# A change to a kernel

A Trainium2 kernel in raw Bass. Each change is traced through the code before it is run; then its result is given, and at the end why.

## The inputs

From the reference program:

~~~python
D_MODEL = 1024
BATCH = 1
SEQ = 256
DEPTH = 2
CHUNK = 64
Q_BLOCK = 128
LN_EPS = 1e-5
SB_HEADS = 8
SB_HEAD_DIM = 64
SB_WIDTH = SB_HEADS * SB_HEAD_DIM
RET_HEADS = 4
RET_HEAD_DIM = 128
RET_WIDTH = RET_HEADS * RET_HEAD_DIM
EVEN_IN = 3 * SB_WIDTH + 4 * RET_WIDTH
EVEN_MIX = SB_WIDTH + RET_WIDTH
DIFF_HEADS = 8
DIFF_HEAD_DIM = 64
DIFF_V_DIM = 2 * DIFF_HEAD_DIM
DIFF_QK = DIFF_HEADS * 2 * DIFF_HEAD_DIM
DIFF_VW = DIFF_HEADS * DIFF_V_DIM
ODD_IN = 2 * DIFF_QK + DIFF_VW
N_GROUPS = 4
EXPERTS_PER_GROUP = 8
N_EXPERTS = N_GROUPS * EXPERTS_PER_GROUP
TOP_K = 2
EXPERT_FF = 512
MOE_BLOCK = 128
N_EVEN = (DEPTH + 1) // 2
N_ODD = DEPTH // 2
GRID_W = 64
CTX_LEN = 256
N_MIXERS = 4
EPS = 1e-6
ROPE_THETA = 10000.0
NEG_INF = -1e30
HEAD_DIM = 64
D_FF = -(-(8 * D_MODEL) // (3 * 256)) * 256
SWA_HEADS = D_MODEL // HEAD_DIM
SWA_KV_HEADS = 4
SWA_WINDOW = 128
NA_HEADS = D_MODEL // HEAD_DIM
NA_KH = 8
NA_KW = 16
NA_QCB = 16
NA_SLAB = 2 * NA_KW
MLA_HEADS = 16
MLA_NOPE = 64
def setup_inputs(seed=0):
    out = dict(first_inputs(seed))
    for name, value in second_inputs(seed + 1).items():
        if name != "x":
            out[name + "_2"] = value
    return out
def setup_inputs(seed=0):
    import zlib
    import numpy as np
    out = dict(_drawn_inputs(seed))
    spreads = {}
    factors = {'b_ada': 2.813,
     'ret_gn_g': 8.0,
     'lambda_q1': 3.441,
     'lambda_k1': 5.108,
     'lambda_q2': 3.379,
     'lambda_k2': 4.735,
     'diff_subln_g': 8.0,
     'moe_b_group': 8.0,
     'moe_b_router': 5.877,
     'b_ada_2': 4.385,
     'g_mix_2': 8.0,
     'g_ffn_2': 2.67,
     'swa_g_q_2': 8.0,
     'swa_g_k_2': 8.0,
     'swa_sink_2': 8.0,
     'na_g_q_2': 8.0,
     'na_g_k_2': 8.0,
     'na_rpb_2': 8.0}
    for name, (base, spread) in spreads.items():
        noise = np.random.default_rng([zlib.crc32(name.encode()), seed]).standard_normal(out[name].shape)
        drawn = base * np.exp(spread * noise) if base else spread * noise
        out[name] = __import__('jax').numpy.asarray(drawn.astype(out[name].dtype))
    for name, factor in factors.items():
        out[name] = (out[name] * factor).astype(out[name].dtype)
    return out
~~~

## The kernel

This version passes the check below. Parts that the changes do not touch are left out, as marked.

~~~python
from contextlib import ExitStack
import numpy as np
import concourse.bass as bass
from concourse import mybir
F32 = mybir.dt.float32
I32 = mybir.dt.int32
ALU = mybir.AluOpType
ACT = mybir.ActivationFunctionType
AX_X = mybir.AxisListType.X
P = 128
D = 1024
KT = D // P
S = 256
# ... lines 14 to 20 left out
D_FF = 2816
FFT = D_FF // P
# ... lines 23 to 37 left out
PASSES = tuple(len(v) for v in PASS_RANKS)
# ... lines 39 to 54 left out
CONST = {}
_at = 0
for _name, _w in (("ident", P), ("ones", P), ("blk64", P), ("rot", P), ("before", P),
                  ("quad", 224), ("swap", P), ("iota", P), ("sbmask", 384), ("namask", 64),
                  ("thresh", 8), ("gthresh", 2 * MAX_GROUPS), ("rev", 2 * N_EXPERTS), ("rstep", 2 * 8),
                  ("rcoef", 2 * 16), ("halfcol", 2), ("one", 1), ("eps_ln", 1),
                  ("eps_rms", 1), ("pid", 1)):
    CONST[_name] = (_at, _at + _w)
    _at += _w
CONST_W = _at
X_BANKS, CTX_BANKS, ALL_BANKS = (0, 1, 2, 3, 4), (5, 6, 7), tuple(range(8))
CHUNKS = -(-FFT // 4)
# ... lines 67 to 73 stand in the diff
    steps = [("sq", 0), ("rms", 0)]
    steps += [("q", i) for i in range(8)] + [("k", 0), ("k", 1), ("v", 0), ("v", 1)]
    steps += [("nrm", 0), ("nrm", 1), ("swap", 0)] + [("nrm", j) for j in range(2, 5)]
    steps += [("head", n) for n in range(HQ + 5)]
    steps += [("out", i) for i in range(8)] + [("sq", 1), ("rms", 1)]
    for c in range(CHUNKS):
        n = range(4 * c, min(4 * c + 4, FFT))
        steps += [("gate", i) for i in n] + [("up", i) for i in n] + [("down", 4 * c + j) for j in range(4)]
# ... lines 82 to 86 left out
COLS = {}
# ... lines 88 to 160 left out
def build(nc, a, out):
    ctx = ExitStack()
    with ctx:
        def sb(name, shape, dt=F32):
            return ctx.enter_context(nc.sbuf_tensor(name, shape, dt))
        def sem(name):
            return ctx.enter_context(nc.semaphore(name))
# ... lines 168 to 174 left out
        mod = sb("mod", [P, 4, 48, 2])
# ... lines 176 to 179 left out
        tiny = sb("tiny", [P, 96])
# ... lines 181 to 185 left out
        bank = [ctx.enter_context(nc.psum_tensor(f"bank{i}", [P, 512], F32)) for i in range(8)]
        def K(name):
            lo, hi = CONST[name]
            return const[:, lo:hi]
        def C(name, i=0, n=None):
            lo, hi = COLS[name]
# ... lines 192 to 194 left out
        after = first[:, 1920:2048]
# ... lines 196 to 199 left out
        both = lambda t, k: t[:, :, k, :]
        def W(lo, *dims):
            n = int(np.prod(dims))
            v = work[:, lo:lo + n]
            if len(dims) == 1:
                return v
            names = "abcd"[:len(dims)]
            return v.rearrange(f"p ({' '.join(names)}) -> p {' '.join(names)}", **dict(zip(names, dims)))
        def X(lo, *dims):
            n = int(np.prod(dims))
            v = scratch[:, lo:lo + n]
            if len(dims) == 1:
                return v
            names = "abcd"[:len(dims)]
            return v.rearrange(f"p ({' '.join(names)}) -> p {' '.join(names)}", **dict(zip(names, dims)))
# ... lines 215 to 241 left out
        ysb = W(6656, D)
# ... lines 243 to 251 left out
        kx, kxs = W(2048, 2, S), W(2560, 2, S)
        wv = W(3072, 2, S)
        rope = work[:, 10240:11264]
        nq = W(0, 8, S)
# ... lines 256 to 269 stand in the diff
        hc = res[:, 1]
        uc = X(2048, KT, S)
        cq = u[:, 1]
        ck, cks, cv = ckv[:, 0:2], ckv[:, 2:4], ckv[:, 4:6]
        cz = [X(0, 512), X(512, 512), W(11520, 512), cq[:, 0:2].rearrange("p a s -> p (a s)")]
        cpT = X(1024, 2, 2, S)
# ... lines 276 to 278 left out
        def csq(j, k):
            if j == 0:
                return W(11264 + S * k, S) if k < 4 else X(3072 + S * (k - 4), S)
            return X(S * k, S)
        def cnsq(j):
            return X(512 * (j % 2), 512)
# ... lines 285 to 294 left out
        bank_of, nth, ahead = [], [], []
# ... lines 296 to 307 left out
        def new_load(src, rel):
            r = state["n"] % RING
            per_pos[r] += 1
            loads.append((r, per_pos[r], src, rel))
            state["n"] += 1
        def job(name, tiles, sources=(), release=None):
# ... lines 314 to 329 left out
        dot_at, dot_nth, down_at = {}, {}, {}
# ... lines 331 to 376 left out
                        ctx_tile("S", i)
# ... lines 378 to 389 left out
        def expert_jobs(l):
            moe_banks.append([last_in[b] for b in X_BANKS])
            for i, ranks in enumerate(PASS_RANKS[l]):
                ctx_jobs(l, i, "g")
                for ph in range(6):
                    phase_at[l, i, ph] = len(loads)
                    for rank in ranks:
                        new_load((l, rank, ph), ("phase", 6 * i + ph + 1))
# ... lines 398 to 403 left out
        def winograd_jobs(name, g, sources):
# ... lines 405 to 407 left out
            for b in (x0, x0, x0, x0, y0, z0, z0):
                new_tile(b)
            for src in sources:
                new_load(src, ("tile", state["t"] - 1))
# ... lines 412 to 422 stand in the diff
        job("spread0", 2)
        ada_jobs(0, 0, 2)
        dot_jobs(0, 4, 8)
        job("adafin0a", 1)
# ... lines 427 to 509 left out
        for L in (2, 3):
# ... lines 511 to 564 left out
        def PT(name, product):
            return tile0[name] + W_TILES.index(product)
# ... lines 567 to 573 left out
        filled = [sem(f"bank{i}_filled") for i in range(8)]
        moved = [sem(f"bank{i}_moved") for i in range(8)]
        loaded = [sem(f"slot{i}_loaded") for i in range(RING)]
        mloaded = [[sem(f"moe{l}_slot{i}_loaded") for i in range(RING)] for l in range(2)]
        down_used = sem("down_slot_used")
# ... lines 579 to 607 left out
        for l in range(2):
            moe.append({n: sem(f"moe{l}_{n}") for n in (
                "selected", "gathered", "xg_by_act", "xg_by_dve", "phase", "silu", "hidden", "turned", "turned_out",
                "y_by_act", "y_by_dve", "spread_ready", "scattered", "summed", "step")})
        chain_v, chain_a = sem("dve_step"), sem("act_step")
        chain_adac = sem("modulation_sums_turned")
        res_ready = sem("residual_complete")
        nsq_done = sem("head_squares_ready")
        wroute_in = sem("router_weights_loaded")
# ... lines 617 to 622 stand in the diff
            "head_squares", "head_normed", "second_key_squares", "second_key_normed"))
        c_z, c_e, c_p = sem("ctx_maxima"), sem("ctx_exponentials"), sem("ctx_probabilities")
        def is_filled(eng, t):
            eng.wait_ge(filled[bank_of[t]], nth[t])
        def is_moved(eng, t):
            eng.wait_ge(moved[bank_of[t]], nth[t])
        def T(name, i=0):
            return tile0[name] + i
        def B(t):
            return bank[bank_of[t]]
        block = ctx.enter_context(nc.Block())
        @block.sync
        def _(sp):
            def expert_load(l, e, ph, r, landed):
# ... lines 637 to 643 left out
                sp.dma_start(dst, src).then_inc(landed, 16)
            def expert_id(at):
                return sp.value_load(info[0:1, at], min_val=1, max_val=N_EXPERTS)
            def left_over(l):
                m = moe[l]
                sp.wait_ge(info_done, 2 * l + 2)
                more = sp.value_load(info[0:1, 0:1], min_val=1, max_val=MAX_GROUPS)
                with sp.Fori(0, more) as i:
                    e = [expert_id(bass.ds(1 + RANKED + GRP * i + j, 1)) for j in range(GRP)]
                    for ph in range(6):
                        freed, first = 6 * PASSES[l] + ph - 2, 1
# ... lines 655 to 660 left out
                        if ph < 3 and first < freed:
                            sp.wait_ge(m["phase"], 6 * i + first + (freed - first) * ((i + 7) >> 3))
                        else:
                            sp.wait_ge(m["phase"], 6 * i + (max(first, freed) if ph < 3 else freed))
# ... lines 665 to 670 left out
            for n, (r, count, src, _) in enumerate(loads):
# ... lines 672 to 674 left out
                if behind:
                    l = behind[0]
                    sp.wait_ge(moe[l]["phase"], more * 6 + (6 * PASSES[l] - 2 + (n - moe_end[l]) // GRP))
                elif n >= RING:
# ... lines 679 to 681 left out
                    elif kind == "context":
                        is_filled(sp, clast[v])
                    elif kind == "dots":
                        sp.wait_ge(dots_done, v)
                    elif kind == "phase":
                        sp.wait_ge(moe[loads[n - RING][2][0]]["phase"], v)
                    else:
                        sp.wait_ge(down_used, v)
                if isinstance(src, tuple):
                    l, rank, ph = src
                    if n == phase_at[l, 1 if l == 0 else 0, 0]:
                        sp.wait_ge(info_done, 2 * l + 1)
                    if l == 0 and rank < GRP:
                        held[rank] = FIXED[rank]
                    elif ph == 0:
                        held[rank] = expert_id(slice(1 + rank, 2 + rank))
                    expert_load(l, held[rank], ph, r, loaded[r])
# ... lines 699 to 707 stand in the diff
                if ahead[t] is not None:
                    is_moved(pe, ahead[t])
                return B(t)
            def mm(o, l, r, start=True, stop=True):
                return pe.matmul(o, l, r, start=start, stop=stop, skip_group_check=True)
            def slot(n):
                r, count, src, _ = loads[n]
                pe.wait_ge(loaded[r], 16 * count)
                return ring[:, r, :].rearrange("p (k n) -> p k n", n=src.shape[2])
            def panel_slots(name):
                n = slot0[name]
                s0, s1 = slot(n), slot(n + 1)
                return lambda k: (s0, s1)[k // 4][:, k % 4]
            def ada(L, g0, g1):
                pe.wait_ge(condrep_done, 1)
                for g in range(g0, g1):
# ... lines 724 to 729 left out
                    r.then_inc(filled[bank_of[t]], 1)
            def ada_sums(L, part):
# ... lines 732 to 735 left out
                lo = CONST["quad"][0]
# ... lines 737 to 739 left out
                r.then_inc(filled[bank_of[t]], 1)
            def project(name, rhs, width, tiles=4, first_tile=0, w=None):
                w = w or panel_slots(name)
                for i in range(tiles):
# ... lines 744 to 747 left out
                    r.then_inc(filled[bank_of[t]], 1)
            def project_tokens(name, streams, c0, c1, first_tile=0, w=None):
                w = w or panel_slots(name)
                i = 0
                for s in range(streams):
                    for tb in range(2):
# ... lines 754 to 759 left out
                        r.then_inc(filled[bank_of[t]], 1)
            def one_tile(t, calls):
# ... lines 762 to 764 left out
                r.then_inc(filled[bank_of[t]], 1)
            def ln_sums(name, n_sq):
# ... lines 767 to 777 left out
                r.then_inc(filled[bank_of[t]], 1)
# ... lines 779 to 786 left out
                def rhs(k):
                    if k not in seen:
                        if k < U_DVE:
                            pe.wait_ge(u_dve, U_DVE * n + k + 1)
                        else:
                            pe.wait_ge(u_act, (KT - U_DVE) * n + k - U_DVE + 1)
                        seen.add(k)
                    return u[:, 0, k]
# ... lines 795 to 814 left out
            def ctx(*point):
                for kind, i in points[point]:
                    if kind == "rms":
# ... lines 818 to 821 left out
                        r.then_inc(filled[bank_of[ctile[kind, i]]], 1)
# ... lines 823 to 836 left out
                    elif kind == "head":
# ... lines 838 to 846 left out
                            one_tile(ctile["S", i], lambda o: [
                                (o[:, S * b:S * b + S], cq[at, i // 2, P * b:P * b + P], keys) for b in range(2)])
# ... lines 849 to 856 left out
                        if 3 <= i < HQ + 3:
# ... lines 858 to 865 left out
                            r.then_inc(filled[bank_of[t]], 1)
# ... lines 867 to 898 left out
            def square_sums(t, n_sq, width, squares):
# ... lines 900 to 903 left out
                r.then_inc(filled[bank_of[t]], 1)
# ... lines 905 to 995 left out
            def odd():
# ... lines 997 to 1012 left out
                for n in range(DIFF_HEADS + 3):
# ... lines 1014 to 1021 left out
                    if 2 <= n < DIFF_HEADS + 2:
# ... lines 1023 to 1029 left out
                        r.then_inc(filled[bank_of[t]], 1)
# ... lines 1031 to 1058 left out
            def routing(l):
# ... lines 1060 to 1069 left out
                r.then_inc(filled[bank_of[t]], 1)
                for i in range(4):
# ... lines 1072 to 1076 left out
                    r.then_inc(filled[bank_of[t]], 1)
# ... lines 1078 to 1089 left out
                for i in range(2):
# ... lines 1091 to 1096 left out
                    r.then_inc(filled[bank_of[t]], 1)
            def experts(l):
# ... lines 1099 to 1101 left out
                def one_pass(i, experts, slot_of, ctx):
# ... lines 1103 to 1124 left out
                    pe.wait_ge(m["hidden"], i + 1)
# ... lines 1126 to 1171 left out
                def rhs(k):
                    if k not in seen:
                        pe.wait_ge(u_act, base + k + 1)
                        seen.add(k)
                    return u[:, 0, k]
# ... lines 1177 to 1184 left out
            def attention(L):
                for n in range(HQ + 4):
                    if n < HQ:
                        tiles = [T(f"aS{L}.{n}", d) for d in range(2)]
                        for t in tiles:
                            open_tile(t)
                        for far in range(2):
                            for d in range(2):
# ... lines 1193 to 1202 left out
                                if far:
                                    r.then_inc(filled[bank_of[tiles[d]]], 1)
                    if 2 <= n < HQ + 2:
                        v = n - 2
                        for d in range(2):
# ... lines 1208 to 1213 left out
                            r.then_inc(filled[bank_of[t]], 1)
# ... lines 1215 to 1233 left out
            def ffn(L):
                ru = u_in(U_N[L][1])
                lo, hi = slice(0, P), slice(P, S)
                def sums_ready(at, n):
                    pe.wait_ge(wsum_done, SUMS_AT[L] + 4 * at + W_SUMS[n])
                def tokens_ready(at, n):
                    pe.wait_ge(tsum_done, TOKENS_AT[L] + 4 * at + T_SUMS[n])
                def product(g, name, w, rhs):
                    t = PT(f"gu{L}.{g}", name)
                    o = open_tile(t)
                    fresh = name in ("p1", "p2", "p7")
                    for m in range(2):
                        for k in range(4):
                            r = mm(o[:, P * m:P * m + P], w(k)[:, P * m:P * m + P], rhs(k), fresh and m + k == 0, k == 3)
                    r.then_inc(filled[bank_of[t]], 1)
                def half(g, i):
                    s = slot(slot0[f"gu{L}.{g}"] + i)
                    return lambda k, c: s[:, k, 2 * P * c:2 * P * c + 2 * P]
                def early(g):
                    w = half(g, 0)
                    product(g, "p1", lambda k: w(k, 0), lambda k: ru(k)[:, lo])
                def p2(g):
                    w = half(g, 1)
                    product(g, "p2", lambda k: w(k, 0), lambda k: ru(4 + k)[:, lo])
                def p7(g):
                    sums_ready(g, "s3")
                    tokens_ready(0, "t3")
                    w = half(g, 0)
                    product(g, "p7", lambda k: w(k, 1), lambda k: u[:, 0, k, hi])
# ... lines 1263 to 1274 stand in the diff
                    product(g, "p4", lambda k: w(k, 1), lambda k: usum[:, 2, k])
                for g in range(GU_PANELS + 1):
                    if g < GU_PANELS:
                        early(g)
                    if g:
                        p5(g - 1)
                    if g < GU_PANELS:
                        p2(g)
                    if g:
                        p3(g - 1)
                    if g < GU_PANELS:
                        p7(g)
                    if g:
# ... lines 1288 to 1318 stand in the diff
                    ctx("rms2a")
                ru = u_in(U_N[L][0])
                if L == 2:
                    for g in range(3):
# ... lines 1323 to 1385 left out
        def _(act):
# ... lines 1387 to 1389 left out
            def deviation(tile, o, width, n, eps):
                is_filled(act, tile)
                f(o, B(tile)[:, 0:width], ACT.Sqrt, scale=1.0 / n, bias=K(eps)).then_inc(moved[bank_of[tile]], 1)
            def layer_norm(name, which, L):
                for k in range(KT):
                    cnt["cent"] += 1
                    act.wait_ge(cent_done, cnt["cent"])
                    f(X(S * k, S), x[:, k], ACT.Square).then_inc(sq_act, 1)
# ... lines 1398 to 1403 left out
            def modulate(L, half):
# ... lines 1405 to 1407 left out
                for k in range(U_DVE, KT):
                    f(u[:, 0, k], x[:, k], ACT.Identity, scale=mod[:, L, 24 * half + 8 + k, 0:1],
                      bias=mod[:, L, 24 * half + k, 0:1]).then_inc(u_act, 1)
# ... lines 1411 to 1414 left out
            def copy_tile(t, o, width, func=ACT.Copy, **kw):
                is_filled(act, t)
                f(o, B(t)[:, 0:width], func, **kw).then_inc(moved[bank_of[t]], 1)
            def ctx(*point):
                for kind, i in points[point]:
# ... lines 1420 to 1426 left out
                                is_moved(act, ctile["down", 4 * (CHUNKS - 1) + k // 2])
                            f(csq(i, k), hc[:, k], ACT.Square).then_inc(c_sq, 1)
                    elif kind == "rms":
# ... lines 1430 to 1432 left out
                        for k in range(KT):
                            act.wait_ge(c_cent, KT * i + k + 1)
                            f(uc[:, k], uc[:, k], ACT.Identity, bias=mod[:, L, 24 * half + k, 1:2]).then_inc(c_u, 1)
# ... lines 1436 to 1458 left out
                    elif kind == "head":
                        if i < HQ:
                            act.wait_ge(c_z, i + 1)
                            sm = tiny[:, 16 + 16 * (i % 4):32 + 16 * (i % 4)]
                            t = ctile["S", i]
# ... lines 1464 to 1470 left out
                            r.then_inc(moved[bank_of[t]], 1)
# ... lines 1472 to 1479 left out
                            is_filled(act, ctile["down", i - 1])
# ... lines 1481 to 1500 left out
            def pad_heads(t, o0, o1_):
                is_filled(act, t)
                f(o0, B(t)[:, 0:S], ACT.Identity, scale=K("halfcol")[:, 0:1])
                f(o1_, B(t)[:, 0:S], ACT.Identity, scale=K("halfcol")[:, 1:2]).then_inc(moved[bank_of[t]], 1)
            def even():
# ... lines 1506 to 1510 left out
                for b in range(2):
# ... lines 1512 to 1514 left out
                    f(sb_l, sb_l, ACT.Ln, bias=K("one")).then_inc(sb_e, 1)
# ... lines 1516 to 1564 left out
            def experts(l):
# ... lines 1566 to 1578 left out
                def one_pass(i, ctx):
                    act.wait_ge(m["gathered"], 2 * i + 1)
                    for k in range(4):
                        f(xg[:, k], bank[0][:, P * k:P * k + P], ACT.Identity, scale=mod[:, l, 32 + k, 0:1],
                          bias=mod[:, l, 24 + k, 0:1]).then_inc(m["xg_by_act"], 1)
# ... lines 1584 to 1607 left out
            def rms(L, half, name):
# ... lines 1609 to 1611 left out
                for k in range(KT):
                    if half == 1:
                        is_moved(act, T(f"out{L}.{k // 4}", k % 4))
                    elif L == 3:
                        act.wait_ge(x_done, k + 1)
# ... lines 1617 to 1619 left out
                for k in range(KT):
                    cnt["cent"] += 1
                    act.wait_ge(cent_done, cnt["cent"])
                    f(u[:, 0, k], u[:, 0, k], ACT.Identity, bias=mod[:, L, 24 * half + k, 0:1]).then_inc(u_act, 1)
# ... lines 1624 to 1657 left out
            def attention(L):
                def exps(q):
# ... lines 1660 to 1664 left out
                    f(z[:, S:2 * S], B(tS)[:, S:2 * S], ACT.Exp, bias=sm[:, 4:5],
                      accum_out=sm[:, 6:7]).then_inc(moved[bank_of[tS]], 1)
# ... lines 1667 to 1681 left out
            def ffn(L):
                def pair_of(t):
                    return B(t)[:, 0:S].rearrange("p (a n) -> p a n", a=2)
                def keep(g, name, i):
                    t = PT(f"gu{L}.{g}", name)
                    is_filled(act, t)
                    f(kept[g % 2][:, i], pair_of(t), ACT.Copy).then_inc(moved[bank_of[t]], 1)
                for g in range(GU_PANELS + 1):
# ... lines 1690 to 1695 left out
                    if g:
# ... lines 1697 to 1699 left out
                        f(hidden[:, 2 * g - 2:2 * g, P:S], pair_of(t), ACT.Silu).then_inc(moved[bank_of[t]], 1)
# ... lines 1701 to 1709 left out
                f(first_product, B(t)[:, :], ACT.Copy).then_inc(moved[bank_of[t]], 1)
# ... lines 1711 to 1742 left out
        def _(dve):
            cnt = {"chain": 0, "cent": 0, "x": 0, "u": 0, "xs": 0}
            def step(ins):
                cnt["chain"] += 1
                ins.then_inc(chain_v, 1)
                dve.wait_ge(chain_v, cnt["chain"])
            tt, ts, stt = dve.tensor_tensor, dve.tensor_scalar, dve.scalar_tensor_tensor
            def ada(L, g0, g1):
                for g in range(g0, g1):
# ... lines 1752 to 1755 left out
                    dve.transpose(adaT[:, :], B(t)[:, :]).then_inc(moved[bank_of[t]], 1)
# ... lines 1757 to 1761 left out
            def ada_sums(L, part):
# ... lines 1763 to 1766 left out
                tt(mod[:, L, a0:a1], B(t)[:, 0:2 * (a1 - a0)].rearrange("p (a c) -> p a c", c=2), bias,
                   ALU.add).then_inc(moved[bank_of[t]], 1)
# ... lines 1769 to 1771 left out
            def spread(n, at):
                step(tt(spread_in[n].rearrange("p (k m) -> p k m", m=P), ident.unsqueeze(1).broadcast_to([P, KT, P]),
                        cond[:, at:at + KT].unsqueeze(2).broadcast_to([P, KT, P]), ALU.mult))
                dve.tensor_copy(tiny[:, 90:91], tiny[:, 91:92]).then_inc(spread_done, 1)
# ... lines 1776 to 1789 left out
            def dots_ready(L, part):
                dve.wait_ge(dots_done, dot_nth[L, 7 if part == "a" else 23])
# ... lines 1792 to 1842 left out
                            t = ctile["S", i]
# ... lines 1844 to 1864 left out
                                is_moved(dve, ctile["down", i - 4])
# ... lines 1866 to 1892 left out
            def add_mixer(L):
                cnt["xs"] += 1
                dve.wait_ge(xs_done, cnt["xs"])
                for g in range(2):
                    for i in range(4):
                        t, k = T(f"out{L}.{g}", i), 4 * g + i
                        is_filled(dve, t)
                        stt(x[:, k], B(t)[:, 0:S], mod[:, L, 16 + k, 0:1], x[:, k], ALU.mult,
                            ALU.add).then_inc(moved[bank_of[t]], 1)
                    if L == 0 and g == 0:
                        ada_sums(2, "b")
            def even():
                dve.memset(tiny[:, :], 0.0).then_inc(chain_v, 1)
# ... lines 1906 to 1926 left out
                def sb_distances(b):
                    if b:
                        is_filled(dve, T("sbO0", 1))
                    for i in range(4):
                        t = T(f"sbS{b}", i)
                        is_filled(dve, t)
                        tt(sb_z[:, i], B(t)[:, 0:384], K("sbmask"), ALU.add).then_inc(moved[bank_of[t]], 1)
# ... lines 1934 to 1936 left out
                    stt(sb_l, sb_t, -2.0, sb_z, ALU.mult, ALU.add).then_inc(sb_d, 1)
# ... lines 1938 to 1940 left out
                def sb_exponents(b):
                    for i in range(4):
                        t = T(f"sbR{b}", i)
                        is_filled(dve, t)
                        tt(sb_z[:, i], sb_z[:, i], B(t)[:, 0:384], ALU.subtract).then_inc(moved[bank_of[t]], 1)
                    for i in range(4):
                        is_moved(dve, T(f"sbR{b}", i))
                    dve.tensor_copy(tiny[:, 90:91], tiny[:, 91:92]).then_inc(sb_a, 1)
# ... lines 1949 to 1975 left out
                for h in range(4):
                    t = T("retS", h)
                    is_filled(dve, t)
                    tt(ret_p[:, h], B(t)[:, 0:384], decay[:, h], ALU.mult).then_inc(moved[bank_of[t]], 1)
# ... lines 1980 to 1984 left out
                for h in range(2):
# ... lines 1986 to 1988 left out
                    stt(v, B(t)[:, :].rearrange("p (a s) -> p a s", a=2), -1.0 / P, v, ALU.mult,
                        ALU.add).then_inc(moved[bank_of[t]], 1)
# ... lines 1991 to 2006 left out
            def odd():
                modulate(1, 0)
                ctx("ln0b")
                tt(tiny[:, 0:2], C("lam", 0, 2), C("lam", 2, 2), ALU.mult).then_inc(lam_p, 1)
# ... lines 2011 to 2025 left out
                for n in range(DIFF_HEADS + 2):
                    if n < DIFF_HEADS:
                        sm = tiny[:, 16 + 16 * (n % 2):32 + 16 * (n % 2)]
                        for m in range(2):
                            t = T(f"dS{n}", m)
                            is_filled(dve, t)
                            stt(dz3[n % 3][:, m], dist, -(2.0 ** -(n + 1)), B(t)[:, 0:384], ALU.mult,
                                ALU.add).then_inc(moved[bank_of[t]], 1)
# ... lines 2034 to 2061 left out
                for i in range(5):
# ... lines 2063 to 2065 left out
                    for k in ((2 * i - 2, 2 * i - 1) if i else ()):
                        t = T("dB", k)
                        is_filled(dve, t)
                        stt(o1[:, k], o1[:, k], tiny[:, 6:7], B(t)[:, 0:S], ALU.mult,
                            ALU.mult).then_inc(moved[bank_of[t]], 1)
# ... lines 2071 to 2073 left out
            def routing(l):
# ... lines 2075 to 2101 left out
                tt(lg, logits, bias, ALU.add).then_inc(moved[bank_of[t]], 1)
# ... lines 2103 to 2142 left out
                dve.tensor_copy(rank, B(t)[:, 0:96]).then_inc(moved[bank_of[t]], 1)
# ... lines 2144 to 2215 left out
            def experts(l):
# ... lines 2217 to 2233 left out
                def one_pass(i, ctx):
                    stt(selT, drow[:, 0], slotcol, drow[:, 2], ALU.is_equal, ALU.mult)
                    stt(selT2, drow[:, 1], slotcol, drow[:, 3], ALU.is_equal, ALU.mult).then_inc(m["step"], 1)
# ... lines 2237 to 2239 left out
                    for k in range(4, 8):
                        ts(xg[:, k], bank[1][:, P * (k - 4):P * (k - 4) + P], mod[:, l, 32 + k, 0:1],
                           mod[:, l, 24 + k, 0:1], ALU.mult, ALU.add).then_inc(m["xg_by_dve"], 1)
# ... lines 2243 to 2252 left out
                    tt(hid, sil, bank[3][:, :], ALU.mult).then_inc(m["hidden"], 1)
# ... lines 2254 to 2271 left out
                for k in range(KT):
                    stt(x[:, k], acc[:, k], mod[:, l, 40 + k, 0:1], x[:, k], ALU.mult, ALU.add).then_inc(res_ready, 1)
# ... lines 2274 to 2276 left out
            def rms(L, half, name):
# ... lines 2278 to 2282 left out
                else:
                    dve.wait_ge(x_done, KT)
# ... lines 2285 to 2289 left out
            def add_second(L, names, gate):
                for k, t in enumerate(names):
                    is_filled(dve, t)
                    stt(x[:, k], B(t)[:, 0:S], mod[:, L, gate + k, 0:1], x[:, k], ALU.mult,
                        ALU.add).then_inc(moved[bank_of[t]], 1)
            def head_norms(L):
                def rotate(i):
# ... lines 2297 to 2300 left out
                    tt(w, B(t)[:, 0:S], rope[:, 256:512], ALU.mult).then_inc(moved[bank_of[t]], 1)
                    step(tt(v, v, rope[:, 0:256], ALU.mult))
                    tt(v, v, w, ALU.add).then_inc(nrm_done, 1)
                if L == 2:
                    dve.wait_ge(rope_in, 16)
                    for kind, i in steps2:
                        if kind == "nrm":
# ... lines 2308 to 2311 left out
                            stt(v, v, g, r, ALU.mult, ALU.mult).then_inc(nrm_q, 1)
# ... lines 2313 to 2317 left out
                for i in range(16):
# ... lines 2319 to 2326 left out
                    stt(v, v, g, r, ALU.mult, ALU.mult).then_inc(nrm_q, 1)
# ... lines 2328 to 2378 left out
            def weight_sums(L, g, names):
                s0, s1 = (slot_loaded(slot0[f"gu{L}.{g}"] + i) for i in range(2))
                a11, a12, a21, a22 = s0[:, :, 0:2 * P], s1[:, :, 0:2 * P], s0[:, :, 2 * P:], s1[:, :, 2 * P:]
                block_sums(L, g, names, a11, a12, a21, a22, wsum[g % 2])
            def block_sums(L, at, names, a11, a12, a21, a22, to):
# ... lines 2384 to 2399 stand in the diff
                if halves:
                    halves(0)
                tt(to[:, 0], b12, b11, ALU.subtract).then_inc(tsum_done, 1)
                if halves:
                    halves(1)
                dve.wait_ge(tsum_done, base + T_SUMS["t1"])
                tt(b12, b22, b12, ALU.subtract).then_inc(tsum_done, 1)
                tt(to[:, 1], b22, to[:, 0], ALU.subtract).then_inc(tsum_done, 1)
                dve.wait_ge(tsum_done, base + T_SUMS["t2"])
                tt(to[:, 2], b21, to[:, 1], ALU.subtract).then_inc(tsum_done, 1)
            def ffn(L):
                lo, hi = slice(0, P), slice(P, S)
                def pair_of(t):
                    return B(t)[:, 0:S].rearrange("p (a n) -> p a n", a=2)
                def u_half(i):
# ... lines 2415 to 2430 stand in the diff
                    if g + 1 < GU_PANELS:
# ... lines 2432 to 2439 stand in the diff
                        is_filled(dve, t)
                        v = kept[(g - 1) % 2]
                        tt(v[:, 2], v[:, 2], pair_of(t), ALU.add).then_inc(moved[bank_of[t]], 1)
                    if g < GU_PANELS:
                        t = PT(name, "p2")
                        is_moved(dve, PT(name, "p1"))
                        is_filled(dve, t)
                        tt(hidden[:, 2 * g:2 * g + 2, lo], kept[g % 2][:, 0], pair_of(t), ALU.add)\
                            .then_inc(moved[bank_of[t]], 1)
                    if g:
                        is_moved(dve, PT(last, "p7"))
                        is_moved(dve, PT(last, "p3"))
                        h = hidden[:, 2 * g - 2:2 * g, hi]
                        tt(h, h, v[:, 2], ALU.mult).then_inc(hidden_done, 1)
                    if g + 1 < GU_PANELS:
# ... lines 2455 to 2460 stand in the diff
                        is_filled(dve, t)
                        tt(v[:, 1], v[:, 1], pair_of(t), ALU.add).then_inc(moved[bank_of[t]], 1)
                        is_moved(dve, t)
                        dve.wait_ge(gate_done, GU_PANELS * (L - 2) + g)
                        h = hidden[:, 2 * g - 2:2 * g, lo]
# ... lines 2466 to 2469 left out
                        dots(3, 8 + g, 9 + g)
                for i in range(1, FFT // 2):
                    down_sums(i)
                    if L == 2 and i < 7:
# ... lines 2474 to 2502 stand in the diff
                    spread(2, KT)
                head_norms(L)
                attention(L)
                weight_sums(L, 0, ("s1", "s3", "s2", "s4"))
# ... lines 2507 to 2545 left out
def lay_out(inputs):
# ... lines 2547 to 2562 left out
    parts = [col(g["c"]), col(g["c_2"]), col(g["c_ctx_2"]), col(g["ln1_g"]), col(g["ln1_b"]), col(g["ln2_g"]),
# ... lines 2564 to 2580 left out
    gu = g["w_gate_up_2"].reshape(2, D, 2, FFT, P)
# ... lines 2582 to 2610 left out
~~~

## The check

Each version is built for the chip and then run in the instruction-level simulator with its race detector on. The run must end, and the outputs must be finite and agree with the reference within bounds. A version can fail by a data race, a semaphore race, a deadlock, NaN or inf, wrong values, a read of memory that it has not written, or a refusal by the build. The simulator fills memory that was never written with NaN and refuses most reads of bytes that still belong to an earlier tile.

## Change 1, to the kernel above

~~~diff
--- before.py
+++ after.py
@@ -67,7 +67,8 @@
 U_DVE = 6
 NORM_PAIRS = (4, 0, 1, 2, 3)
 GU_PANELS = FFT // 2
-W_TILES = ("p1", "p6", "p5", "p3", "p2", "p7", "p4")
+TAIL = FFT // 2 - 3
+W_TILES = ("p1", "p6", "p5", "p3", "p2", "p7", "p4", "p4b")
 def gate_up(n, up):
     return n // 2, n % 2 + 2 * up
 def context_steps():
@@ -256,14 +257,13 @@
         nk = W(2048, 8, S)
         nv = W(4096, 2, D)
         hidden = W(0, FFT, S)
-        wsum = [W(5632 + 3072 * (1 - p), 3, 4, 2 * P) for p in range(2)]
-        dsum = [W(5632 + 1536 * p, 3, 512) for p in range(2)]
+        wsum = [[W(5632 + 3072 * (1 - p) + 1024 * i, 4, 2 * P) for i in range(3)] for p in range(2)]
+        dsum = [[W(lo, 512) for lo in v] for v in ((5632, 6144, 6656), (7168, 7680, 8192), (10752, 11264, 11776))]
         usum = X(256, 3, 4, P)
         kept = [X(1792 + 768 * p, 3, 2, P) for p in range(2)]
-        hsum = [X(3328 + 384 * p, 3, P) for p in range(2)]
-        parts = X(0, 2, 4, P)
-        first_product, third_part = W(8704, 512), W(5632 + 3072 - 512, 512)
-        total = X(1024, KT, S)
+        hsum = [X(lo, 3, P) for lo in (3328, 3712, 2048)]
+        second_sum, fourth_sum, low_part, high_part = (X(512 * i, 4, P) for i in range(4))
+        first_product = W(8704, 512)
         pT = X(0, 4, 4, S)
         zbuf = {2: [W(4096 + 512 * i, 512) for i in range(6)], 3: [W(6144 + 512 * i, 512) for i in range(6)]}
         btab = W(9216, 4, 6, GRID_W)
@@ -412,11 +412,11 @@
         def down_jobs(L):
             v = a["w_down_2"]
             tile0[f"down{L}"] = state["t"]
-            for b in (6, 4, 5, 1, 7, 3, 2):
+            for b in (6, 4, 5, 1, 7, 3, 2, 0):
                 new_tile(b)
             for i in range(FFT // 2):
                 down_at[L, i] = len(loads)
-                new_load(v[L - 2, i].rearrange("p (k n) -> p k n", n=D), ("down", (L - 2) * (FFT // 2 - 1) + i + 1) if i < FFT // 2 - 1
+                new_load(v[L - 2, i].rearrange("p (k n) -> p k n", n=D), ("down", (L - 2) * TAIL + i + 1) if i < TAIL
                          else ("tile", state["t"] - 1))
                 if L == 2 and 1 <= i < 7:
                     dot_jobs(3, 17 + i, 18 + i)
@@ -617,6 +617,7 @@
         out_done = sem("output_stored")
         wsum_done, tsum_done = sem("weight_sums_ready"), sem("token_sums_ready")
         gate_done, hidden_done, x_done = sem("gate_ready"), sem("hidden_ready"), sem("residual_by_ffn")
+        x_part = sem("residual_in_part")
         dist_in, x_in = sem("distances_loaded"), sem("input_loaded")
         c_sq, c_cent, c_u = sem("ctx_squares"), sem("ctx_scaled"), sem("ctx_modulated")
         c_nsq, c_nrm, c_nsq3, c_nrm3 = (sem(f"ctx_{n}") for n in (
@@ -699,9 +700,13 @@
                 else:
                     dst = ring[:, r, :].rearrange("p (k n) -> p k n", n=src.shape[2])
                     sp.dma_start(dst, src).then_inc(loaded[r], 16)
+            sp.wait_ge(x_done, KT + 4)
+            sp.dma_start(out[:, 0:4], x[:, 0:4]).then_inc(out_done, 16)
+            sp.wait_ge(x_part, 24)
+            sp.dma_start(out[:, 4:8, P:S], x[:, 4:8, P:S]).then_inc(out_done, 16)
             sp.wait_ge(x_done, 2 * KT)
-            sp.dma_start(out, x).then_inc(out_done, 16)
-            sp.wait_ge(out_done, 16)
+            sp.dma_start(out[:, 4:8, 0:P], x[:, 4:8, 0:P]).then_inc(out_done, 16)
+            sp.wait_ge(out_done, 48)
         @block.tensor
         def _(pe):
             def open_tile(t):
@@ -1263,12 +1268,12 @@
                 def p6(g):
                     sums_ready(g, "s2")
                     tokens_ready(0, "t2")
-                    product(g, "p6", lambda k: wsum[g % 2][:, 1, k], lambda k: usum[:, 1, k])
+                    product(g, "p6", lambda k: wsum[g % 2][1][:, k], lambda k: usum[:, 1, k])
                 def p5(g):
-                    product(g, "p5", lambda k: wsum[g % 2][:, 0, k], lambda k: usum[:, 0, k])
+                    product(g, "p5", lambda k: wsum[g % 2][0][:, k], lambda k: usum[:, 0, k])
                 def p3(g):
                     sums_ready(g, "s4")
-                    product(g, "p3", lambda k: wsum[g % 2][:, 2, k], lambda k: u[:, 0, 4 + k, hi])
+                    product(g, "p3", lambda k: wsum[g % 2][2][:, k], lambda k: u[:, 0, 4 + k, hi])
                 def p4(g):
                     tokens_ready(0, "t4")
                     w = half(g, 1)
@@ -1288,31 +1293,48 @@
                         p4(g - 1)
                     if g < GU_PANELS:
                         p6(g)
-                for i in range(FFT // 2):
-                    w = slot(down_at[L, i])
+                def operands(i):
                     pe.wait_ge(hidden_done, HIDDEN_AT[L] + 2 * ((i + FFT // 2) // 2 + 1))
-                    h, h2, d, e = hidden[:, i], hidden[:, i + FFT // 2], dsum[i % 2], hsum[i % 2]
-                    def part(name, lhs, rhs):
-                        t = PT(f"down{L}", name)
-                        o = B(t) if i else open_tile(t)
-                        for m in range(4):
-                            r = mm(o[:, P * m:P * m + P], lhs[:, P * m:P * m + P], rhs, i + m == 0, i == FFT // 2 - 1)
-                        if i == FFT // 2 - 1:
-                            r.then_inc(filled[bank_of[t]], 1)
-                        return r
-                    part("p1", w[:, 0, 0:512], h[:, lo])
-                    part("p2", w[:, 1, 0:512], h2[:, lo])
+                    return slot(down_at[L, i]), hidden[:, i], hidden[:, i + FFT // 2], dsum[i % 3], hsum[i % 3]
+                def part(name, i, lhs, rhs, tiles=4):
+                    t = PT(f"down{L}", name)
+                    o = B(t) if i else open_tile(t)
+                    for m in range(tiles):
+                        r = mm(o[:, P * m:P * m + P], lhs[:, P * m:P * m + P], rhs, i + m == 0, False)
+                    return r
+                for i in range(TAIL):
+                    w, h, h2, d, e = operands(i)
+                    part("p1", i, w[:, 0, 0:512], h[:, lo])
+                    part("p2", i, w[:, 1, 0:512], h2[:, lo])
                     sums_ready(GU_PANELS + i, "s2")
                     tokens_ready(1 + i, "t2")
-                    part("p6", d[:, 1], e[:, 1])
-                    part("p5", d[:, 0], e[:, 0])
+                    part("p6", i, d[1], e[:, 1])
+                    part("p5", i, d[0], e[:, 0])
                     sums_ready(GU_PANELS + i, "s4")
-                    part("p3", d[:, 2], h2[:, hi])
-                    part("p7", w[:, 0, 512:1024], h[:, hi])
+                    part("p3", i, d[2], h2[:, hi])
+                    part("p7", i, w[:, 0, 512:1024], h[:, hi])
                     tokens_ready(1 + i, "t4")
-                    r = part("p4", w[:, 1, 512:1024], e[:, 2])
-                    if i < FFT // 2 - 1:
-                        r.then_inc(down_used, 1)
+                    part("p4", i, w[:, 1, 512:768], e[:, 2], 2)
+                    part("p4b", i, w[:, 1, 768:1024], e[:, 2], 2).then_inc(down_used, 1)
+                ends = [operands(i) for i in range(TAIL, FFT // 2)]
+                def last(name, lhs, rhs, tiles=4):
+                    t = PT(f"down{L}", name)
+                    for m in range(tiles):
+                        for j in range(3):
+                            r = mm(B(t)[:, P * m:P * m + P], lhs(ends[j])[:, P * m:P * m + P], rhs(ends[j]), False, j == 2)
+                    r.then_inc(filled[bank_of[t]], 1)
+                last("p1", lambda v: v[0][:, 0, 0:512], lambda v: v[1][:, lo])
+                last("p2", lambda v: v[0][:, 1, 0:512], lambda v: v[2][:, lo])
+                sums_ready(GU_PANELS + TAIL + 2, "s2")
+                tokens_ready(TAIL + 3, "t2")
+                last("p6", lambda v: v[3][1], lambda v: v[4][:, 1])
+                last("p7", lambda v: v[0][:, 0, 512:1024], lambda v: v[1][:, hi])
+                last("p5", lambda v: v[3][0], lambda v: v[4][:, 0])
+                sums_ready(GU_PANELS + TAIL + 2, "s4")
+                last("p3", lambda v: v[3][2], lambda v: v[2][:, hi])
+                tokens_ready(TAIL + 3, "t4")
+                last("p4", lambda v: v[0][:, 1, 512:768], lambda v: v[4][:, 2], 2)
+                last("p4b", lambda v: v[0][:, 1, 768:1024], lambda v: v[4][:, 2], 2)
             def second(L):
                 rms_sums(f"rms{L}a", RMS_N[L][0])
                 if L == 2:
@@ -2384,16 +2406,16 @@
                 base = SUMS_AT[L] + 4 * at
                 for n in names:
                     if n == "s1":
-                        r = tt(to[:, 0], a21, a22, ALU.add)
+                        r = tt(to[0], a21, a22, ALU.add)
                     elif n == "s3":
                         dve.wait_ge(wsum_done, base + W_SUMS["s1"])
                         r = tt(a21, a11, a21, ALU.subtract)
                     elif n == "s2":
                         dve.wait_ge(wsum_done, base + W_SUMS["s1"])
-                        r = tt(to[:, 1], to[:, 0], a11, ALU.subtract)
+                        r = tt(to[1], to[0], a11, ALU.subtract)
                     else:
                         dve.wait_ge(wsum_done, base + W_SUMS["s2"])
-                        r = tt(to[:, 2], a12, to[:, 1], ALU.subtract)
+                        r = tt(to[2], a12, to[1], ALU.subtract)
                     r.then_inc(wsum_done, 1)
             def token_sums(L, at, b11, b12, b21, b22, to, halves=None):
                 base = TOKENS_AT[L] + 4 * at
@@ -2415,16 +2437,16 @@
                     dve.wait_ge(u_act, U_N[L][1] + 4 * i + 4)
                 def down_sums(i):
                     n = FFT // 2
-                    if i >= 2:
-                        dve.wait_ge(down_used, (n - 1) * (L - 2) + i - 1)
+                    if i >= 3:
+                        dve.wait_ge(down_used, TAIL * (L - 2) + i - 2)
                     else:
-                        is_filled(dve, PT(f"gu{L}.{GU_PANELS - 2}", "p3"))
+                        is_filled(dve, PT(f"gu{L}.{GU_PANELS - 2 + i // 2}", "p3"))
                     w = slot_loaded(down_at[L, i])
                     block_sums(L, GU_PANELS + i, ("s1", "s3", "s2", "s4"), w[:, 0, 0:512], w[:, 1, 0:512],
-                               w[:, 0, 512:1024], w[:, 1, 512:1024], dsum[i % 2])
+                               w[:, 0, 512:1024], w[:, 1, 512:1024], dsum[i % 3])
                     dve.wait_ge(hidden_done, HIDDEN_AT[L] + 2 * ((i + n) // 2 + 1))
                     token_sums(L, 1 + i, hidden[:, i, lo], hidden[:, i, hi], hidden[:, i + n, lo], hidden[:, i + n, hi],
-                               hsum[i % 2])
+                               hsum[i % 3])
                 token_sums(L, 0, u[:, 0, 0:4, lo], u[:, 0, 0:4, hi], u[:, 0, 4:8, lo], u[:, 0, 4:8, hi], usum, u_half)
                 for g in range(GU_PANELS + 1):
                     name, last = f"gu{L}.{g}", f"gu{L}.{g - 1}"
@@ -2432,8 +2454,6 @@
                         if g:
                             is_filled(dve, PT(last, "p5"))
                         weight_sums(L, g + 1, ("s1", "s3"))
-                    elif g < GU_PANELS:
-                        down_sums(0)
                     if g:
                         t = PT(last, "p7")
                         is_moved(dve, PT(last, "p5"))
@@ -2455,6 +2475,8 @@
                         if g:
                             is_filled(dve, PT(last, "p3"))
                         weight_sums(L, g + 1, ("s2", "s4"))
+                    elif g < GU_PANELS:
+                        down_sums(0)
                     if g:
                         t = PT(last, "p4")
                         is_moved(dve, PT(last, "p6"))
@@ -2474,29 +2496,39 @@
                         dots(3, 17 + i, 18 + i)
                 if L == 2:
                     dots_ready(3, "b")
-                def sum_of(o, one, name):
+                def read(name):
                     t = PT(f"down{L}", name)
                     is_filled(dve, t)
-                    return tt(o, one, B(t)[:, :].rearrange("p (a n) -> p a n", a=4), ALU.add)
-                def add_half(c):
-                    for k in range(4 * c, 4 * c + 4):
-                        stt(x[:, k], total[:, k], mod[:, L, 40 + k, 0:1], x[:, k], ALU.mult, ALU.add).then_inc(x_done, 1)
+                    return B(t)[:, :].rearrange("p (a n) -> p a n", a=4)
                 def freed(r, name):
                     t = PT(f"down{L}", name)
                     r.then_inc(moved[bank_of[t]], 1)
                     is_moved(dve, t)
+                def add(k, at, v, done):
+                    stt(x[:, k, at], v, mod[:, L, 40 + k, 0:1], x[:, k, at], ALU.mult, ALU.add).then_inc(done, 1)
                 one = first_product.rearrange("p (a n) -> p a n", a=4)
-                third = third_part.rearrange("p (a n) -> p a n", a=4)
                 is_moved(dve, PT(f"down{L}", "p1"))
-                freed(sum_of(total[:, 0:4, lo], one, "p2"), "p2")
-                freed(sum_of(parts[:, 0], one, "p6"), "p6")
-                freed(sum_of(parts[:, 1], parts[:, 0], "p5"), "p5")
-                freed(sum_of(total[:, 0:4, hi], parts[:, 1], "p3"), "p3")
-                sum_of(total[:, 4:8, hi], parts[:, 1], "p7")
-                freed(sum_of(third, parts[:, 0], "p7"), "p7")
-                add_half(0)
-                freed(sum_of(total[:, 4:8, lo], third, "p4"), "p4")
-                add_half(1)
+                freed(tt(low_part, one, read("p2"), ALU.add), "p2")
+                for k in range(4):
+                    add(k, lo, low_part[:, k], x_part)
+                freed(tt(second_sum, one, read("p6"), ALU.add), "p6")
+                step(tt(high_part, second_sum, read("p7"), ALU.add))
+                for k in range(4, 8):
+                    add(k, lo, high_part[:, k - 4], x_part)
+                freed(tt(fourth_sum, second_sum, read("p5"), ALU.add), "p5")
+                freed(tt(high_part, fourth_sum, read("p7"), ALU.add), "p7")
+                for k in range(4, 8):
+                    add(k, hi, high_part[:, k - 4], x_part)
+                freed(tt(low_part, fourth_sum, read("p3"), ALU.add), "p3")
+                for k in range(4):
+                    add(k, hi, low_part[:, k], x_done)
+                dve.wait_ge(x_part, 12 * (L - 2) + 8)
+                for c, name in enumerate(("p4", "p4b")):
+                    t = PT(f"down{L}", name)
+                    is_filled(dve, t)
+                    for m in range(2):
+                        add(4 + 2 * c + m, lo, B(t)[:, P * m:P * m + P], x_done)
+                    dve.tensor_copy(tiny[:, 92 + c:93 + c], tiny[:, 91:92]).then_inc(moved[bank_of[t]], 1)
             def second(L):
                 rms(L, 0, f"rms{L}a")
                 if L == 2:
~~~

### Trace

1. Hunks in order:
 - `TAIL` = 22//2 - 3 = 8; `W_TILES` gains "p4b" as index 7.
 - `wsum` and `dsum` become lists, `dsum` and `hsum` get three buffers, and `second_sum`, `fourth_sum`, `low_part`, `high_part` replace `parts`, `third_part`, `total`.
 - `down_jobs` adds a tile in bank 0 and changes the load releases.
 - Semaphore `x_part` is new, and three output DMAs replace one.
 - TensorE: list indexing, and down panels 8, 9, 10 regrouped by product in `last`.
 - VectorE: list indexing, ring-of-three waits, `down_sums(0)` moved later in trip g = 10, new final sums.

2. Tile map. The banks (6,4,5,1,7,3,2,0) go to p1, p6, p5, p3, p2, p7, p4, p4b. Does the eighth name disturb the gate/up tiles? `winograd_jobs` makes seven tiles and `PT` only adds an index. No gate/up line uses "p4b", so nothing moves. The release `("tile", state["t"] - 1)` now names p4b, which is the last product TensorE issues, so panels 8 to 10 free their slots after their last read.

3. `down_used`. TensorE increments it once per i in 0..7, so 8 per layer. The load releases name (L-2)*8+i+1 with i < 8: 1..8, then 9..16. VectorE waits for 8*(L-2)+i-2 when i >= 3: i = 3 gives 1 (panel 0 finished), i = 6 gives 4, i = 10 gives 8 (panel 7 finished). Each is the previous user of buffer i%3. All values are reachable.

4. Does `ends` deadlock? It waits for hidden_done and the loads of panels 8, 9, 10. Those loads need older slots, freed by older panels, dots or tiles. `sums_ready(GU_PANELS + 10, ...)` needs `down_sums(10)`, which needs only panel 7 done. No wait points back to the tail. The value of `RING` is left out; the loads ahead of the three are released by work issued before the tail.

5. SBUF spans of `dsum`, in words. `wsum[1]` is 5632..8704 and `wsum[0]` is 8704..11776. `dsum[0]` is 5632..7168 and `dsum[1]` is 7168..8704, both inside `wsum[1]`, used by odd panel 9. TensorE reads it in p6(9), p5(9), p3(9), in that order. `is_filled` for panel 9 + i//2 gives panel 9's p3 at i = 0 and 1. `dsum[2]` is 10752..12288 and meets `wsum[0][2]` (10752..11776), read by p3(10). At i = 2 the wait is for panel 10's p3. Closed.

6. Who else uses 11776..12288? `csq(0, k)` reaches 11264+1024 = 12288, so the space exists, and `cz[2]` ends at 12032. Both are context buffers, whose printed points come before the layer-2 feed-forward. `btab` is 9216..10752 and stops where `dsum[2]` starts. Other views are in lines left out.

7. `hsum[2]` is X 2048..2432, inside `kept[0]` (1792..2560), which even panel 10 uses. Can `token_sums` of `down_sums(2)` overwrite it early? ACT's writes there were waited on through is_moved before VectorE used them. VectorE's own reads precede `block_sums` in its queue, and that has `dve.wait_ge(wsum_done, base + W_SUMS["s2"])`, met by a later instruction of the same queue. The Trainium skill's PSUM page says the VectorE queue is strict FIFO, and engine-attached increments fire on completion. The reads are therefore over. `hsum[0]` and `hsum[1]` begin at 3328, where `kept[1]` ends.

8. Moving `down_sums(0)`. In trip g = 10 it waits for panel 9's p3; TensorE issues early(10), p5(9), p2(10), p3(9) without needing panel-0 down sums. It needs hidden_done of 2*(11//2+1) = 12, so panels 0..5. Panel 10's s2 and s4 were made at g = 9, so wsum_done keeps its count order. Closed.

9. TensorE tail operands. Panels 8, 9, 10 use buffers 2, 0, 1, all distinct. p1 and p2 read weight and hidden parts that the sums do not alter. p7 reads `w[:, 0, 512:1024]` (altered by s3) and h's `hi` half (altered by the second token sum); both precede the s2 and t2 that are waited on. p3 follows s4, p4 and p4b follow t4. Tuple indices 0..4 match (w, h, h2, d, e).

10. PSUM flags. `i + m == 0` starts a bank once; the other columns find cleared bits and overwrite, as the PSUM page describes, and all later panels accumulate. p4 and p4b each write 256 columns in separate banks, 2 and 0. p4b's `open_tile` at i = 0 goes through the `ahead` wait for the bank's earlier tile, panel 10's p3, which ScalarE frees. No later start lands in an open bank.

11. Final arithmetic. Before: hi rows 0..3 were p1+p6+p5+p3, hi rows 4..7 p1+p6+p5+p7, lo rows 4..7 p1+p6+p7+p4, lo rows 0..3 p1+p2. The new sequence gives the same, with lo rows 4..7 added to x in two steps: `high_part` first, then the PSUM of p4 (rows 4, 5) and p4b (rows 6, 7). Values agree up to rounding.

12. Hazards there. The four scratch views tile X 0..2048 and touch usum and `kept[0]`, finished before p1 is moved; `hsum[2]` starts at 2048, so p4's operand survives. Is `high_part` rewritten while the lo adds read it? `freed(tt(fourth_sum, ...), "p5")` waits on a later instruction in the same queue, so the adds are done. `low_part` is covered the same way. The second lo add has `dve.wait_ge(x_part, 12 * (L - 2) + 8)`: 8, then 20, the counts after those adds.

13. `moved`. p7 is read twice but `freed` once, on its second read. p4 and p4b are released by a `tensor_copy` behind their two adds, and FIFO completion covers the adds. The copies write `tiny[:, 92:94]`; `even` clears all of tiny and no printed line uses those columns. Each `stt` has at most one PSUM input, which is legal.

14. x consumers. x_done gets 8 per layer: rows 0..3 hi, then rows 4..7 lo. ACT's `act.wait_ge(x_done, k + 1)` at L = 3 sees row k finished, its other half being earlier in the VectorE queue. If ACT's squares go to X(S*k), as in `layer_norm`, k < 4 stays in 0..1024, whose sums are already consumed, and k = 4 needs all `low_part` adds over. That destination line is left out.

15. Output. SP waits 12, then x_part 24 (2*12), then x_done 16: rows 0..3, rows 4..7 hi, rows 4..7 lo. The slices are disjoint in both x and out. The only wait on out_done is the full total 48, so no partial count is relied upon.

16. Weighing. No certain fault remains. The riskiest access is `hsum[2]` over `kept[0]`, closed by the wsum_done waits in `block_sums`; the residual doubt is the hidden users of work 11776..12288 and of tiny columns 92 and 93. The forecast is a pass.

Verdict before the run: it passes the check (chance of passing: 83 in 100).

### Result

The version passed the check.

## Why change 1 passed

A near version failed with a data race:

~~~text
PsumBankConflict: PSUM bank conflict (core 0): DVE READ(bank2) and the earlier PE WRITE(bank2) both use PSUM bank 2, partitions 0-31, and nothing orders them: the earlier instruction is PE instruction #5272 and engine DVE is only synchronized with PE instructions through #5263.
Prior Instruction I-9818 :  PE Matmult out=[dt.float32@bank2_set+384:[[512, 128], [1, 128]]] in=[dt.float32@scratch_set+3968:[[4096, 128], [1, 128]], dt.float32@ring_set+16256:[[24576, 128], [1, 128]]] start_tensor_calc=False stop_tensor_calc=True tile_size=(128, 128) tile_position=(0, 0)  update:S[bank2_filled]++1
[cut]
~~~

From that version to this one (the hunks that bear on the fault; one other is left out):

~~~diff
--- before.py
+++ after.py
@@ -69,5 +69,5 @@
 GU_PANELS = FFT // 2
 TAIL = FFT // 2 - 3
-W_TILES = ("p1", "p6", "p5", "p3", "p2", "p7", "p4")
+W_TILES = ("p1", "p6", "p5", "p3", "p2", "p7", "p4", "p4b")
 def gate_up(n, up):
     return n // 2, n % 2 + 2 * up
@@ -413,5 +413,5 @@
             v = a["w_down_2"]
             tile0[f"down{L}"] = state["t"]
-            for b in (6, 4, 5, 1, 7, 3, 2):
+            for b in (6, 4, 5, 1, 7, 3, 2, 0):
                 new_tile(b)
             for i in range(FFT // 2):
@@ -1297,8 +1297,8 @@
                     pe.wait_ge(hidden_done, HIDDEN_AT[L] + 2 * ((i + FFT // 2) // 2 + 1))
                     return slot(down_at[L, i]), hidden[:, i], hidden[:, i + FFT // 2], dsum[i % 3], hsum[i % 3]
-                def part(name, i, lhs, rhs):
+                def part(name, i, lhs, rhs, tiles=4):
                     t = PT(f"down{L}", name)
                     o = B(t) if i else open_tile(t)
-                    for m in range(4):
+                    for m in range(tiles):
                         r = mm(o[:, P * m:P * m + P], lhs[:, P * m:P * m + P], rhs, i + m == 0, False)
                     return r
@@ -1315,13 +1315,12 @@
                     part("p7", i, w[:, 0, 512:1024], h[:, hi])
                     tokens_ready(1 + i, "t4")
-                    part("p4", i, w[:, 1, 512:1024], e[:, 2]).then_inc(down_used, 1)
+                    part("p4", i, w[:, 1, 512:768], e[:, 2], 2)
+                    part("p4b", i, w[:, 1, 768:1024], e[:, 2], 2).then_inc(down_used, 1)
                 ends = [operands(i) for i in range(TAIL, FFT // 2)]
-                def last(name, lhs, rhs):
+                def last(name, lhs, rhs, tiles=4):
                     t = PT(f"down{L}", name)
-                    for m in range(4):
+                    for m in range(tiles):
                         for j in range(3):
                             r = mm(B(t)[:, P * m:P * m + P], lhs(ends[j])[:, P * m:P * m + P], rhs(ends[j]), False, j == 2)
-                        if name == "p4" and m < 3:
-                            r.then_inc(last_part, 1)
                     r.then_inc(filled[bank_of[t]], 1)
                 last("p1", lambda v: v[0][:, 0, 0:512], lambda v: v[1][:, lo])
@@ -1335,5 +1334,6 @@
                 last("p3", lambda v: v[3][2], lambda v: v[2][:, hi])
                 tokens_ready(TAIL + 3, "t4")
-                last("p4", lambda v: v[0][:, 1, 512:1024], lambda v: v[4][:, 2])
+                last("p4", lambda v: v[0][:, 1, 512:768], lambda v: v[4][:, 2], 2)
+                last("p4b", lambda v: v[0][:, 1, 768:1024], lambda v: v[4][:, 2], 2)
             def second(L):
                 rms_sums(f"rms{L}a", RMS_N[L][0])
@@ -2524,12 +2524,10 @@
                     add(k, hi, low_part[:, k], x_done)
                 dve.wait_ge(x_part, 12 * (L - 2) + 8)
-                t = PT(f"down{L}", "p4")
-                for m in range(4):
-                    if m < 3:
-                        dve.wait_ge(last_part, 3 * (L - 2) + m + 1)
-                    else:
-                        is_filled(dve, t)
-                    add(4 + m, lo, B(t)[:, P * m:P * m + P], x_done)
-                dve.tensor_copy(tiny[:, 90:91], tiny[:, 91:92]).then_inc(moved[bank_of[t]], 1)
+                for c, name in enumerate(("p4", "p4b")):
+                    t = PT(f"down{L}", name)
+                    is_filled(dve, t)
+                    for m in range(2):
+                        add(4 + 2 * c + m, lo, B(t)[:, P * m:P * m + P], x_done)
+                    dve.tensor_copy(tiny[:, 92 + c:93 + c], tiny[:, 91:92]).then_inc(moved[bank_of[t]], 1)
             def second(L):
                 rms(L, 0, f"rms{L}a")
~~~

The place most easily broken is the last product, where VectorE adds finished columns into `x` while TensorE may still be writing the rest. In this version the product is split into "p4" and "p4b", and the `down_jobs` tuple ending `3, 2, 0` puts them in banks 2 and 0. Each reader first runs `is_filled(dve, t)`, and `filled` is incremented only by the last matmul of that tile. So VectorE reads bank 2 after every write to it, while p4b's matmuls go to bank 0.

The near version kept all four column blocks in bank 2 and released the first three one at a time through `last_part`, the fourth through `filled`. The message shows VectorE reading bank2 while synchronized with PE only through #5263; PE #5272 writes `bank2_set+384`, the fourth block, and carries `S[bank2_filled]++1`. Nine matmuls separate them, three blocks of three, so the read is likely the first block's, after the first `last_part` increment. The columns are disjoint but the bank and partitions are the same.

The deciding rule is on the PSUM page and in the message: accesses by two engines must be ordered by bank and quadrant, not by address. The page says such a collision on trn2 raises an error and that disjoint columns still collide, so the near version would be at risk on a chip too (not run).

The trace in hindsight. The forecast was right. Step 10 came closest to what decided it: it puts p4 and p4b "in separate banks, 2 and 0"; step 13 only has p4 and p4b released behind their two adds. The trace never quoted the `is_filled(dve, t)` that precedes those adds, nor asked whether TensorE could still be writing the bank being read, so the closest risk was closed only in part. Steps 6, 13 and 14 left doubts on unprinted users of work 11776..12288, of `tiny` columns 92 and 93, and on the squares' destination; the pass settles these for the simulator. Step 4 left the value of `RING` open; the run ended without deadlock.

To carry over. When a change lets VectorE consume part of a matmul result early, check that the wait covers every TensorE write to that PSUM bank and quadrant, not only the columns being read; a separate bank for each part keeps the overlap legal.
